# A change to a kernel

A Trainium2 kernel in Tile for eight cores. Each change is traced through the code before it is run; then its result is given, and at the end why.

## The inputs

From the reference program:

~~~python
D_MODEL = 1024
BATCH = 1
SEQ = 1024
DEPTH = 1
DEC_BATCH = 1
DEC_SEQ = 1024
PAST_LEN = 128
GRID_W = 64
D_ATTN = D_MODEL // 2
HEAD_DIM = 64
N_Q_HEADS = D_ATTN // HEAD_DIM
N_KV_HEADS = 2
Q_PER_KV = N_Q_HEADS // N_KV_HEADS
KV_WIDTH = N_KV_HEADS * HEAD_DIM
Q_BLOCK = 128
ROPE_THETA = 10000.0
ROPE_SECTION = HEAD_DIM // 2
QK_EPS = 1e-6
D_LRU = D_MODEL - D_ATTN
N_LRU_HEADS = 8
LRU_HEAD_DIM = D_LRU // N_LRU_HEADS
CONV_WIDTH = 4
CONV_LEFT = CONV_WIDTH // 2
LRU_C = 8.0
D_MIX = D_ATTN + D_LRU
D_IN_PROJ = D_ATTN + 2 * KV_WIDTH + 2 * D_LRU
N_GROUPS = 4
EXPERTS_PER_GROUP = 4
N_EXPERTS = N_GROUPS * EXPERTS_PER_GROUP
TOP_K = 2
D_EXPERT = 256
LN_EPS = 1e-5
DEEPNORM_ALPHA = (2.0 * DEPTH) ** 0.25
DEEPNORM_BETA = (8.0 * DEPTH) ** -0.25
kernel_name = 'hymba_rglru_axial_gqa_hmoe_encoder'
~~~

The reference program's inputs, by name, type and shape, before any split over the cores:

~~~text
x_prompt: bfloat16 [1, 1024, 1024]
x_sample: bfloat16 [1, 1024, 1024]
ln_in_g: bfloat16 [1024]
ln_in_b: bfloat16 [1024]
w_in: bfloat16 [1, 1024, 1792]
conv_w: bfloat16 [1, 4, 512]
conv_b: bfloat16 [1, 512]
lru_wa: bfloat16 [1, 2, 8, 64, 64]
lru_ba: bfloat16 [1, 2, 8, 64]
lru_wx: bfloat16 [1, 2, 8, 64, 64]
lru_bx: bfloat16 [1, 2, 8, 64]
lru_lambda: bfloat16 [1, 2, 512]
q_norm_g: bfloat16 [1, 64]
k_norm_g: bfloat16 [1, 64]
attn_out_g: bfloat16 [1, 512]
lru_out_g: bfloat16 [1, 512]
w_out: bfloat16 [1, 1024, 1024]
ln1_g: bfloat16 [1, 1024]
ln1_b: bfloat16 [1, 1024]
router_wg: bfloat16 [1, 1024, 4]
router_bg: bfloat16 [1, 4]
router_we: bfloat16 [1, 1024, 4, 4]
router_be: bfloat16 [1, 4, 4]
exp_w1: bfloat16 [1, 16, 1024, 256]
exp_w3: bfloat16 [1, 16, 1024, 256]
exp_w2: bfloat16 [1, 16, 256, 1024]
ln2_g: bfloat16 [1, 1024]
ln2_b: bfloat16 [1, 1024]
~~~

## The kernel

This version passes the check below. Parts that the changes do not touch are left out, as marked.

~~~python
from contextlib import ExitStack
import ml_dtypes
import numpy as np
import concourse.bass as bass
import concourse.libnrt as ln
import concourse.replica_groups as rg
from concourse import mybir
from concourse.libnrt import PhysicalAddress
BF = mybir.dt.bfloat16
F16 = mybir.dt.float16
U32 = mybir.dt.uint32
F32 = mybir.dt.float32
ACT = mybir.ActivationFunctionType
ALU = mybir.AluOpType
AX = mybir.AxisListType
GROUPS = [list(range(8))]
ALPHA = 2.0 ** 0.25
NCH = 3
def input_shard_spec():
    return {}
def _route_consts():
    p = np.arange(128)
# ... lines 23 to 28 left out
    ones = np.ones((128, 16))
    cf = np.concatenate([sel, tok, thr, iota, big, ones], 1).astype(np.float32)
    tri = (p[:, None] <= p[None, :]).astype(np.float32)
    one = np.ones((128, 128), np.float32)
    return cf, np.stack([tri, one], 1).astype(ml_dtypes.bfloat16)
def _targets(arm):
    r = arm.logical % 8
    base = arm.logical - r
    def phys(k):
        return PhysicalAddress.from_phys(ln.logical_to_physical_core_id(base + k, arm.node_id_4), arm.pa.node_id)
    t = phys(0)
    def mask(k):
        return rg.get_dma_mask_from_physical(phys(k).phys, t.phys)
    return r, t, mask
def _tables():
    S = 1024
    half = 16
    inv = 10000.0 ** (-np.arange(half, dtype=np.float64) / half)
    t = np.arange(S)
    ang_r = (t // 64)[:, None] * inv
    ang_c = (t % 64)[:, None] * inv
    cos = np.zeros((64, S))
    sin = np.zeros((64, S))
    for sec, a in ((0, ang_r), (1, ang_c)):
        for hf in range(2):
            r = slice(sec * 32 + hf * 16, sec * 32 + hf * 16 + 16)
            cos[r] = np.cos(a).T
            sin[r] = np.sin(a).T
    cs = np.stack([np.concatenate([cos, cos]), np.concatenate([sin, sin])], 1)
    rot = np.zeros((128, 128))
    for m in range(128):
# ... lines 60 to 62 left out
        else:
            rot[m - 16, m] = 1.0
    mats = np.zeros((128, 6, 128))
    mats[:, 0] = np.eye(128)
    mats[:, 1] = rot
    for h in range(2):
        mats[64 * h:64 * h + 64, 2, 64 * h:64 * h + 64] = 1.0 / 64
    for m in range(128):
        mats[m % 64, 3, m] = 1.0
        mats[:64, 4, m] = rot[:64, m % 64]
        mats[:64, 5, m] = 1.0 / 64
    return cs.astype(ml_dtypes.bfloat16), mats.astype(ml_dtypes.bfloat16)
def kernel(tc, ins, outs):
    nc = tc.nc
    cs_np, mats_np = _tables()
    cs_d = nc.inline_tensor(cs_np, "rope_tab")
    mats_d = nc.inline_tensor(mats_np, "const_mats")
    cf_np, rm_np = _route_consts()
    cf_d = nc.inline_tensor(cf_np, "route_cols")
    rm_d = nc.inline_tensor(rm_np, "route_mats")
    pid = nc.partition_id()
    j = pid // 2
    seq = pid % 2
    kvh = pid // 4
    es = ExitStack()
    with es:
        cst = es.enter_context(tc.sbuf_pool(name="cst", bufs=1))
        dram = es.enter_context(tc.tile_pool(name="drm", bufs=1, space=bass.MemoryType.DRAM))
        wp = es.enter_context(tc.sbuf_pool(name="wp", bufs=1))
        eab = ExitStack()
        ab = eab.enter_context(tc.sbuf_pool(name="ab", bufs=1))
        cc_ = eab.enter_context(tc.sbuf_pool(name="cp", bufs=1))
        ea = ExitStack()
        pA = ea.enter_context(tc.sbuf_pool(name="pA", bufs=1))
        wrk = ea.enter_context(tc.sbuf_pool(name="wA", bufs=2))
        xs = pA.tile([128, 8, 1024], BF, name="xs")
        xp_r = ins["x_prompt"][0].rearrange("(t p) d -> p t d", p=128)
        xq_r = ins["x_sample"][0].rearrange("(t p) d -> p t d", p=128)
        mats = cst.tile([128, 6, 128], BF, name="mats")
        vr = ab.tile([53, 128], BF, name="vr")
        row = lambda ap, n: ap.rearrange("(c p) -> c p", p=n)
        for q in range(4):
            sl = slice(2 * q, 2 * q + 2)
            nc.sync.dma_start(out=xs[:, sl, :], in_=xp_r[:, sl, :], cond=seq < 1)
            nc.sync.dma_start(out=xs[:, sl, :], in_=xq_r[:, sl, :], cond=seq > 0)
        nc.gpsimd.dma_start(out=mats[:], in_=mats_d[:])
        nc.gpsimd.dma_start(out=vr[0:8, :], in_=row(ins["ln_in_g"][:], 128))
        nc.gpsimd.dma_start(out=vr[8:16, :], in_=row(ins["ln_in_b"][:], 128))
        w_in = pA.tile([128, 8, 512], BF, name="w_in")
        wr = ins["w_in"][0].rearrange("(c p) n -> p c n", p=128)
        nc.sync.dma_start(out=w_in[:, :, 128:192], in_=wr[:, :, bass.ds(kvh * 64 + 512, 64)])
        nc.sync.dma_start(out=w_in[:, :, 192:256], in_=wr[:, :, bass.ds(kvh * 64 + 640, 64)])
        nc.sync.dma_start(out=w_in[:, :, 0:128], in_=wr[:, :, bass.ds(j * 128, 128)])
        nc.sync.dma_start(out=w_in[:, :, 256:384], in_=wr[:, :, bass.ds(j * 128 + 768, 128)])
        nc.sync.dma_start(out=w_in[:, :, 384:512], in_=wr[:, :, bass.ds(j * 128 + 1280, 128)])
        ident = mats[:, 0, :]
        ident32 = cst.tile([128, 128], F32, name="ident32")
        nc.gpsimd.dma_start(out=vr[35:36, 0:64], in_=ins["q_norm_g"][:, :])
# ... lines 121 to 124 left out
        nc.gpsimd.dma_start(out=vr[20:24, :], in_=row(ins["lru_out_g"][0], 128))
        nc.gpsimd.dma_start(out=vr[24:28, :], in_=ins["conv_w"][0][:, bass.ds(j * 128, 128)])
        nc.gpsimd.dma_start(out=vr[28:29, :], in_=ins["conv_b"][:, bass.ds(j * 128, 128)])
        nc.gpsimd.dma_start(out=vr[29:31, :], in_=ins["lru_ba"][0].rearrange("a h i -> a (h i)")[:, bass.ds(j * 128, 128)])
        nc.gpsimd.dma_start(out=vr[31:33, :], in_=ins["lru_bx"][0].rearrange("a h i -> a (h i)")[:, bass.ds(j * 128, 128)])
        nc.gpsimd.dma_start(out=vr[33:35, :], in_=ins["lru_lambda"][0][:, bass.ds(j * 128, 128)])
        nc.gpsimd.dma_start(out=vr[37:45, :], in_=row(ins["ln1_g"][0], 128))
        nc.gpsimd.dma_start(out=vr[45:53, :], in_=row(ins["ln1_b"][0], 128))
        cs = pA.tile([128, 2, 1024], BF, name="cs")
        nc.sync.dma_start(out=cs[:], in_=cs_d[:])
        lw = ab.tile([128, 4, 128], BF, name="lw")
        nc.gpsimd.memset(lw[:], 0.0)
        for k, nm in enumerate(("lru_wa", "lru_wx")):
            src = ins[nm][0].rearrange("a (g h) i o -> g i a h o", h=2)
            for h in range(2):
                nc.sync.dma_start(
                    out=lw[64 * h:64 * h + 64, 2 * k:2 * k + 2, 64 * h:64 * h + 64],
                    in_=src[bass.ds(j, 1), :, :, h, :].rearrange("g i a o -> (g i) a o"))
        xh = pA.tile([128, 2, 1024], BF, name="xh")
        nc.sync.dma_start(out=xh[0:64], in_=ins["x_prompt"][0].rearrange("(h t) d -> t h d", h=2)[bass.ds(pid * 64, 64)])
        nc.sync.dma_start(out=xh[64:128], in_=ins["x_sample"][0].rearrange("(h t) d -> t h d", h=2)[bass.ds(pid * 64, 64)])
        bcI = pA.tile([128, 2, 1024], BF, name="bcI")
        nc.sync.dma_start(out=bcI[:, 0, :], in_=ins["ln_in_g"][:].partition_broadcast(128))
        nc.sync.dma_start(out=bcI[:, 1, :], in_=ins["ln_in_b"][:].partition_broadcast(128))
        w_out = cc_.tile([128, 8, 1024], BF, name="w_out")
        nc.sync.dma_start(out=w_out[:], in_=ins["w_out"][0].rearrange("(c p) n -> p c n", p=128))
        rw = cst.tile([128, 8, 20], BF, name="rw")
        nc.sync.dma_start(out=rw[:, :, 0:4], in_=ins["router_wg"][0].rearrange("(c p) n -> p c n", p=128))
        nc.sync.dma_start(out=rw[:, :, 4:20], in_=ins["router_we"][0].rearrange("(c p) g e -> p c (g e)", p=128))
        rb = cst.tile([128, 20], BF, name="rb")
        nc.sync.dma_start(out=rb[:, 0:4], in_=ins["router_bg"][0].partition_broadcast(128))
        nc.sync.dma_start(out=rb[:, 4:20], in_=ins["router_be"][0].rearrange("g e -> (g e)").partition_broadcast(128))
        cf = cst.tile([128, 188], F32, name="cf")
        nc.sync.dma_start(out=cf[:], in_=cf_d[:])
        rm = cst.tile([128, 2, 128], BF, name="rm")
        nc.sync.dma_start(out=rm[:], in_=rm_d[:])
        bc = cst.tile([128, 4, 1024], BF, name="bc")
        for i, nm in enumerate(("ln1_g", "ln1_b", "ln2_g", "ln2_b")):
            nc.sync.dma_start(out=bc[:, i, :], in_=ins[nm][0].partition_broadcast(128))
        w13 = wp.tile([128, 4, 8, 512], BF, name="w13")
        w2 = wp.tile([128, 4, 2, 1024], BF, name="w2")
        for e in range(4):
            sl1 = lambda nm: ins[nm][0][bass.ds(j * 4 + e, 1)].rearrange("e (c p) n -> p (e c) n", p=128)
            nc.sync.dma_start(out=w13[:, e, :, 0:256], in_=sl1("exp_w1"))
            nc.sync.dma_start(out=w13[:, e, :, 256:512], in_=sl1("exp_w3"))
            nc.sync.dma_start(out=w2[:, e], in_=sl1("exp_w2"))
        eps5 = cst.tile([128, 1], F32, name="eps5")
        nc.vector.memset(eps5[:], 1e-5)
        eps6 = cst.tile([128, 1], F32, name="eps6")
        nc.vector.memset(eps6[:], 1e-6)
        RSQ = ACT.Abs_reciprocal_sqrt
        def ln_stats(pool, src, nm):
            st = pool.tile([128, 2, 6], F32, name=nm + "st")
            for q in range(2):
                nc.vector.bn_stats(out=st[:, q, :], in_=src[:, 512 * q:512 * q + 512])
            mv = pool.tile([128, 2], F32, name=nm + "mv")
            nc.vector.bn_aggr(out=mv[:], in_=st[:].rearrange("p a b -> p (a b)"))
            rs = pool.tile([128, 2], F32, name=nm + "rs")
            nc.scalar.activation(out=rs[:, 0:1], in_=mv[:, 1:2], func=RSQ, bias=eps5[:])
            nc.vector.tensor_scalar(out=rs[:, 1:2], in0=mv[:, 0:1], scalar1=rs[:, 0:1], scalar2=-1.0, op0=ALU.mult, op1=ALU.mult)
            return rs
        qraw = ab.tile([128, 1024], BF, name="qraw")
        kvr = ab.tile([128, 1024], BF, name="kvr")
        xl = ab.tile([128, 1028], BF, name="xl")
        yr = ab.tile([128, 1024], BF, name="yr")
        q0 = ab.tile([128, 1024], BF, name="q0")
        q1 = ab.tile([128, 1024], BF, name="q1")
        k0 = ab.tile([128, 1024], BF, name="k0")
        k1 = ab.tile([128, 1024], BF, name="k1")
        vaug = ab.tile([128, 8, 65], BF, name="vaug")
        hres = cc_.tile([128, 2, 1024], F32, name="hres")
# ... lines 196 to 202 left out
        V = cst.tile([128, 53], F32, name="V")
        vcol = lambda i: V[:, i:i + 1]
        with tc.psum_pool(name="psA", bufs=1) as pa:
            vt0 = pa.tile([128, 16], BF, name="vt0", tag="tr", bufs=2)
            nc.tensor.transpose(vt0[:], vr[0:16, :], ident[0:16, 0:16])
            nc.vector.tensor_copy(out=V[:, 0:16], in_=vt0[:])
            xn = xs
            hT = pA.tile([128, 8, 1024], BF, name="hT")
            rm4 = pA.tile([128, 3, 128], BF, name="rm4")
            cwd = ab.tile([128, 4, 128], BF, name="cwd")
            def rope(half, raw, rows, rotm, diag, onesm, d0, d1):
                sl = slice(512 * half, 512 * half + 512)
                sq = wrk.tile([128, 512], BF, name="sq")
                nc.scalar.activation(out=sq[0:rows], in_=raw[0:rows, sl], func=ACT.Square)
                ss = pa.tile([128, 512], F32, name="ss", tag="pj", bufs=6)
                nc.tensor.matmul(ss[:], lhsT=onesm[0:rows, :], rhs=sq[0:rows, :], start=True, stop=True)
                rst = wrk.tile([128, 512], F32, name="rst")
                nc.scalar.activation(out=rst[:], in_=ss[:], func=RSQ, bias=eps6[:])
                rc = wrk.tile([128, 512], BF, name="rc")
                nc.vector.tensor_tensor(out=rc[0:rows], in0=raw[0:rows, sl], in1=cs[0:rows, 0, sl], op=ALU.mult)
                rs_ = wrk.tile([128, 512], BF, name="rs_")
                nc.vector.tensor_tensor(out=rs_[0:rows], in0=raw[0:rows, sl], in1=cs[0:rows, 1, sl], op=ALU.mult)
                rt = pa.tile([128, 512], F32, name="rt", tag="pj", bufs=6)
                nc.tensor.matmul(rt[:], lhsT=diag[0:rows, :], rhs=rc[0:rows, :], start=True, stop=False)
                nc.tensor.matmul(rt[:], lhsT=rotm[0:rows, :], rhs=rs_[0:rows, :], start=False, stop=True)
                nc.vector.tensor_tensor(out=d0[0:64, sl], in0=rt[0:64], in1=rst[0:64], op=ALU.mult)
                nc.vector.tensor_tensor(out=d1[64:128, sl], in0=rt[64:128], in1=rst[64:128], op=ALU.mult)
            diag4 = pA.tile([128, 2, 128], BF, name="diag4")
            for half in range(2):
                mv = wrk.tile([128, 4, 2], F32, name="mvA")
                sm = wrk.tile([128, 2, 2], F32, name="smA")
                for t in range(4):
                    src = xs[:, 4 * half + t, :]
                    if t % 2 == 0:
                        st = wrk.tile([128, 2, 6], F32, name="stA")
                        for q in range(2):
                            nc.vector.bn_stats(out=st[:, q, :], in_=src[:, 512 * q:512 * q + 512])
                        nc.vector.bn_aggr(out=mv[:, t, :], in_=st[:].rearrange("p a b -> p (a b)"))
                    else:
                        jk = wrk.tile([128, 1024], BF, name="jk", bufs=1)
                        nc.scalar.activation(out=jk[:], in_=src, func=ACT.Identity, scale=1.0 / 1024, accum_out=mv[:, t, 0:1])
                        nc.scalar.activation(out=jk[:], in_=src, func=ACT.Square, scale=1.0 / 32, accum_out=sm[:, t // 2, 0:1])
                        nc.vector.tensor_scalar(out=sm[:, t // 2, 1:2], in0=mv[:, t, 0:1], scalar1=mv[:, t, 0:1], scalar2=None, op0=ALU.mult)
                        nc.vector.tensor_tensor(out=mv[:, t, 1:2], in0=sm[:, t // 2, 0:1], in1=sm[:, t // 2, 1:2], op=ALU.subtract)
                rs = wrk.tile([128, 4], F32, name="rsA")
                for p_ in range(2):
                    nc.scalar.activation(out=rs[:, 2 * p_:2 * p_ + 2], in_=mv[:, 2 * p_:2 * p_ + 2, 1], func=RSQ, bias=eps5[:])
                for t in range(4):
                    nc.vector.tensor_scalar(out=xn[:, 4 * half + t, :], in0=xs[:, 4 * half + t, :], scalar1=mv[:, t, 0:1], scalar2=rs[:, t:t + 1], op0=ALU.subtract, op1=ALU.mult)
                sl = slice(512 * half, 512 * half + 512)
                for c in range(8):
                    tp = pa.tile([128, 512], BF, name="tp", tag="tr", bufs=2)
                    for t in range(4):
                        nc.tensor.transpose(tp[:, 128 * t:128 * t + 128], xn[:, 4 * half + t, 128 * c:128 * c + 128], ident)
                    if c % 2 == 0:
                        nc.scalar.activation(out=hT[:, c, sl], in_=tp[:], func=ACT.Identity, scale=vcol(c), bias=vcol(8 + c))
                    else:
                        nc.vector.tensor_scalar(out=hT[:, c, sl], in0=tp[:], scalar1=vcol(c), scalar2=vcol(8 + c), op0=ALU.mult, op1=ALU.add)
                if half == 0:
                    vt1 = pa.tile([128, 53], BF, name="vt1", tag="tr", bufs=2)
                    nc.tensor.transpose(vt1[:], vr[:], ident[0:53, 0:53])
                    nc.vector.tensor_copy(out=V[:, 16:53], in_=vt1[:, 16:53])
                    for i, (src, g_) in enumerate(((1, 35), (4, 36))):
                        nc.vector.tensor_scalar(out=rm4[:, i, :], in0=mats[:, src, :], scalar1=vcol(g_), scalar2=None, op0=ALU.mult)
                    for i, (src, g_) in enumerate(((0, 35), (3, 36))):
                        nc.vector.tensor_scalar(out=diag4[:, i, :], in0=mats[:, src, :], scalar1=vcol(g_), scalar2=None, op0=ALU.mult)
                    for q in range(4):
                        nc.gpsimd.tensor_scalar(out=cwd[:, q, :], in0=ident, scalar1=vcol(24 + q), scalar2=None, op0=ALU.mult)
                for m in (1, 0, 2, 3):
                    pj = pa.tile([128, 512], F32, name="pj", tag="pj", bufs=6)
                    for c in range(8):
                        nc.tensor.matmul(pj[:], lhsT=w_in[:, c, 128 * m:128 * m + 128], rhs=hT[:, c, sl], start=c == 0, stop=c == 7)
                    if m == 0:
                        nc.scalar.copy(out=qraw[:, sl], in_=pj[:])
                    elif m == 1:
                        nc.vector.tensor_copy(out=kvr[:, sl], in_=pj[:])
                    elif m == 2:
                        nc.vector.tensor_copy(out=xl[:, 2 + 512 * half:2 + 512 * half + 512], in_=pj[:])
                    else:
                        nc.scalar.copy(out=yr[:, sl], in_=pj[:])
                rope(half, kvr, 64, rm4[:, 1, :], diag4[:, 1, :], mats[:, 5, :], k0, k1)
                rope(half, qraw, 128, rm4[:, 0, :], diag4[:, 0, :], mats[:, 2, :], q0, q1)
                vt = pa.tile([128, 4, 64], BF, name="vt", tag="tr", bufs=2)
                for t in range(4):
                    nc.tensor.transpose(vt[:, t, :], kvr[64:128, 512 * half + 128 * t:512 * half + 128 * t + 128], mats[64:128, 0, 64:128])
                nc.vector.tensor_copy(out=vaug[:, 4 * half:4 * half + 4, 0:64], in_=vt[:])
            nc.gpsimd.tensor_copy(out=ident32[:], in_=ident)
            nc.gpsimd.tensor_scalar(out=bcI[:, 1, :], in0=bcI[:, 1, :], scalar1=ALPHA, scalar2=None, op0=ALU.mult)
            for half in range(2):
                rs = ln_stats(wrk, xh[:, half, :], "lnH")
                nc.gpsimd.tensor_scalar(out=rs[:], in0=rs[:], scalar1=ALPHA, scalar2=None, op0=ALU.mult)
                nc.scalar.activation(out=hres[:, half, :], in_=xh[:, half, :], func=ACT.Identity, scale=rs[:, 0:1], bias=rs[:, 1:2])
                nc.gpsimd.tensor_tensor(out=hres[:, half, :], in0=hres[:, half, :], in1=bcI[:, 0, :], op=ALU.mult)
                nc.gpsimd.tensor_tensor(out=hres[:, half, :], in0=hres[:, half, :], in1=bcI[:, 1, :], op=ALU.add)
            for c in range(8):
                nc.gpsimd.tensor_scalar(out=w_out[:, c, :], in0=w_out[:, c, :], scalar1=vcol(16 + c), scalar2=None, op0=ALU.mult)
            Wg = cst.tile([128, 8, 20], F32, name="Wg")
            Wb = cst.tile([128, 8, 20], F32, name="Wb")
            for c in range(8):
                nc.gpsimd.tensor_scalar(out=Wg[:, c, :], in0=rw[:, c, :], scalar1=vcol(37 + c), scalar2=None, op0=ALU.mult)
                nc.gpsimd.tensor_scalar(out=Wb[:, c, :], in0=rw[:, c, :], scalar1=vcol(45 + c), scalar2=None, op0=ALU.mult)
        ea.close()
        eb = ExitStack()
        wrk = eb.enter_context(tc.sbuf_pool(name="wB", bufs=1, reuse_waits="tile"))
        mT = ab.tile([128, 2, 8, 2, 64], BF, name="mT")
        rT = [cc_.tile([128, 2, 8, 64], BF, name=f"rT{h}") for h in range(2)]
        with tc.psum_pool(name="psB", bufs=1, reuse_waits="tile") as pb:
            sp = cst.tile([128, 2], F32, name="sp")
            sp2 = cst.tile([128, 2], F32, name="sp2")
            lam = V[:, 33:35]
            nc.vector.tensor_scalar(out=sp[:], in0=lam, scalar1=-1.0, scalar2=None, op0=ALU.mult)
            nc.vector.tensor_tensor(out=sp2[:], in0=sp[:], in1=lam, op=ALU.max)
            nc.vector.tensor_scalar(out=sp[:], in0=sp[:], scalar1=0.0, scalar2=None, op0=ALU.max)
            nc.scalar.activation(out=sp2[:], in_=sp2[:], func=ACT.Exp, scale=-1.0)
            nc.scalar.activation(out=sp2[:], in_=sp2[:], func=ACT.Ln, bias=1.0)
            nc.vector.tensor_tensor(out=sp[:], in0=sp[:], in1=sp2[:], op=ALU.add)
            p4 = cst.tile([128, 2], F32, name="p4")
            n4 = cst.tile([128, 2], F32, name="n4")
            n8 = cst.tile([128, 2], F32, name="n8")
            nc.vector.tensor_scalar(out=p4[:], in0=sp[:], scalar1=4.0, scalar2=None, op0=ALU.mult)
            nc.vector.tensor_scalar(out=n4[:], in0=sp[:], scalar1=-4.0, scalar2=None, op0=ALU.mult)
            nc.vector.tensor_scalar(out=n8[:], in0=sp[:], scalar1=-8.0, scalar2=None, op0=ALU.mult)
            hb = cst.tile([128, 4], F32, name="hb")
            nc.vector.tensor_scalar(out=hb[:], in0=V[:, 29:33], scalar1=0.5, scalar2=None, op0=ALU.mult)
            yg = wrk.tile([128, 1024], BF, name="yg")
            xc = wrk.tile([128, 1024], BF, name="xc")
            pc = pb.tile([128, 1024], F32, name="pc", tag="s", bufs=3)
            for half in range(2):
                for q in range(4):
                    nc.tensor.matmul(pc[:, 512 * half:512 * half + 512], lhsT=cwd[:, q, :], rhs=xl[:, 512 * half + q:512 * half + q + 512], start=q == 0, stop=q == 3)
            nc.scalar.activation(out=xc[:], in_=pc[:], func=ACT.Identity, bias=vcol(28))
            nc.scalar.activation(out=yg[:], in_=yr[:], func=ACT.Gelu_apprx_tanh)
            ths, tis, tts, avs, a2s, ws, hs = [], [], [], [], [], [], []
            for d in range(2):
                th = wrk.tile([128, 1024], F32, name=f"th{d}")
                ti = wrk.tile([128, 1024], BF, name=f"ti{d}")
                for k, dst in ((0, th), (1, ti)):
                    pg = pb.tile([128, 1024], F32, name="pg", tag="s", bufs=3)
                    for half in range(2):
                        nc.tensor.matmul(pg[:, 512 * half:512 * half + 512], lhsT=lw[:, 2 * k + d, :], rhs=xc[:, 512 * half:512 * half + 512], start=True, stop=True)
                    nc.scalar.activation(out=dst[:], in_=pg[:], func=ACT.Tanh, scale=0.5, bias=hb[:, 2 * k + d:2 * k + d + 1])
                nc.gpsimd.tensor_tensor(out=ti[:], in0=ti[:], in1=xc[:], op=ALU.mult)
                nc.gpsimd.tensor_tensor(out=ti[:], in0=ti[:], in1=xc[:], op=ALU.add)
                ths.append(th)
                tis.append(ti)
            for d in range(2):
                tt = wrk.tile([128, 1024], BF, name=f"tt{d}")
                nc.scalar.activation(out=tt[:], in_=ths[d][:], func=ACT.Tanh, scale=p4[:, d:d + 1], bias=p4[:, d:d + 1])
                tts.append(tt)
            for d in range(2):
                a2 = wrk.tile([128, 1024], BF, name=f"a2{d}")
                nc.scalar.activation(out=a2[:], in_=ths[d][:], func=ACT.Exp, scale=n8[:, d:d + 1], bias=n8[:, d:d + 1])
                nc.vector.scalar_tensor_tensor(out=tts[d][:], in0=a2[:], scalar=1.0, in1=tts[d][:], op0=ALU.add, op1=ALU.mult)
            for d in range(2):
                av = ths[d]
                nc.scalar.activation(out=av[:], in_=ths[d][:], func=ACT.Exp, scale=n4[:, d:d + 1], bias=n4[:, d:d + 1])
            for d in range(2):
                nc.scalar.activation(out=tts[d][:], in_=tts[d][:], func=ACT.Sqrt, scale=0.25)
            for d in range(2):
                av, u = ths[d], tis[d]
                nc.vector.tensor_tensor(out=u[:], in0=u[:], in1=tts[d][:], op=ALU.mult)
                h_ = wrk.tile([128, 1024], F32, name=f"h{d}")
                if d == 0:
                    nc.vector.tensor_tensor_scan(out=h_[:], data0=av[:], data1=u[:], initial=0.0, op0=ALU.mult, op1=ALU.add)
                else:
                    nc.vector.tensor_tensor_scan(out=h_[:, ::-1], data0=av[:, ::-1], data1=u[:, ::-1], initial=0.0, op0=ALU.mult, op1=ALU.add)
                hs.append(h_)
            nc.gpsimd.tensor_tensor(out=hs[0][:], in0=hs[0][:], in1=hs[1][:], op=ALU.add)
            for half in range(2):
                nc.vector.tensor_tensor(out=mT[:, half, :, 1, :], in0=hs[0][:, 512 * half:512 * half + 512].rearrange("p (r t) -> p r t", r=8),
                                        in1=yg[:, 512 * half:512 * half + 512].rearrange("p (r t) -> p r t", r=8), op=ALU.mult)
            mx = ab.tile([128, 2, 8], BF, name="mx")
            def rowmax(half, h):
                rows = slice(0, 64) if h == 0 else slice(64, 128)
                qh, kh = (q0, k0) if h == 0 else (q1, k1)
                for t in range(4 * half, 4 * half + 4):
                    s1 = pb.tile([128, 1024], F32, name="s1", tag="s", bufs=3)
# ... lines 380 to 382 left out
                mr = pb.tile([1, 512], F32, name="mr", tag="tp", bufs=1)
# ... lines 384 to 387 left out
            for half in range(2):
                on = wrk.tile([128, 4, 128], BF, name=f"on{half}")
                for h in range(2):
                    rowmax(half, h)
                for h in range(2):
                    crow = slice(0, 65) if h == 0 else slice(0, 128)
                    qh, kh = (q0, k0) if h == 0 else (q1, k1)
                    pt = wrk.tile([128, 8, 512], BF, name="pt", bufs=2)
                    for kp in range(4):
                        st = pb.tile([128, 2, 512], F32, name="st", tag="s", bufs=3)
                        for q in range(2):
                            kt = 2 * kp + q
                            nc.tensor.matmul(st[:, q, :], lhsT=kh[crow, 128 * kt:128 * kt + 128], rhs=qh[crow, 512 * half:512 * half + 512], start=True, stop=True)
                        nc.scalar.activation(out=pt[:, 2 * kp:2 * kp + 2, :], in_=st[:], func=ACT.Exp, scale=0.125)
                    for t in range(4):
                        o = pb.tile([128, 65], F32, name="o", tag="o", bufs=1)
                        for kt in range(8):
                            nc.tensor.matmul(o[:], lhsT=pt[:, kt, 128 * t:128 * t + 128], rhs=vaug[:, kt, :], start=kt == 0, stop=kt == 7)
                        rc = wrk.tile([128, 1], F32, name="rco", bufs=2)
                        nc.vector.reciprocal(out=rc[:], in_=o[:, 64:65])
                        nc.vector.tensor_scalar(out=on[:, t, 64 * h:64 * h + 64], in0=o[:, 0:64], scalar1=rc[:], scalar2=None, op0=ALU.mult)
                tpo = pb.tile([128, 4, 128], BF, name="tpo", tag="tp", bufs=1)
# ... lines 410 to 417 left out
        nrow = [cc_.tile([128, 1024], BF, name=f"nrow{h}") for h in range(2)]
        flg = cst.tile([128, 2, 8], F32, name="flg")
        aF = cst.tile([128, 8, 2, 8], F32, name="aF")
        hall = dram.tile([2, 8, 128, 1024], BF, name="hall")
        one_c = cst.tile([128, 1], BF, name="one_c")
        nc.vector.memset(one_c[:], 1.0)
        one32 = cst.tile([128, 128], F32, name="one32")
        nc.gpsimd.memset(one32[:], 1.0)
        sC = eb.enter_context(tc.sbuf_pool(name="sC", bufs=2, reuse_waits="tile"))
        with tc.psum_pool(name="psC", bufs=1, reuse_waits="tile") as pp:
            cb = pp.tile([128, 2, 20], F32, name="cb", tag="lg", bufs=1)
# ... lines 429 to 431 left out
            csb = cst.tile([128, 2, 20], F32, name="csb")
            nc.vector.tensor_copy(out=csb[:, 0, :], in_=cb[:, 0, :])
            nc.vector.tensor_tensor(out=csb[:, 1, :], in0=cb[:, 1, :], in1=rb[:], op=ALU.add)
            def bcast_rows(cc, half):
                inc = cc.remote_dma_broadcast_einops(hall[half], nrow[half][:], remote_sem=cc.sems[0], repeat="R p f -> S R p f")
                cc.wait_inc(cc.sems[0], inc, acquire=[hall[half]])
            for half in range(2):
                r_ = rT[half]
                sqm = sC.tile([128, 2, 8, 64], BF, name="sqm")
                nc.vector.tensor_tensor(out=sqm[:], in0=r_[:], in1=r_[:], op=ALU.mult)
                ssp = pp.tile([128, 2], F32, name="ssp", tag="m", bufs=1)
# ... lines 443 to 447 left out
                rr = sC.tile([128, 2], F32, name="rr")
                nc.scalar.activation(out=rr[:], in_=ssp[:], func=RSQ, scale=1.0 / 512, bias=eps5[:])
                m1 = sC.tile([128, 1024], F32, name="m1")
                for a in (1, 0):
                    po = pp.tile([128, 1024], F32, name=f"po{a}", tag=f"po{a}", bufs=1)
# ... lines 453 to 456 left out
                tp = pp.tile([128, 8, 128], F32, name="tpc", tag="tr", bufs=1)
                m1T = sC.tile([128, 8, 128], F32, name="m1T", bufs=1)
# ... lines 459 to 465 left out
                lg = pp.tile([128, 20], F32, name="lg", tag="lg", bufs=1)
                for c in range(8):
                    nc.tensor.matmul(lg[:], lhsT=m1T[:, c, :], rhs=Wg[:, c, :], start=c == 0, stop=c == 7)
                L = sC.tile([128, 20], F32, name="L")
                nc.vector.scalar_tensor_tensor(out=L[:], in0=csb[:, 0, :], scalar=rs[:, 1:2], in1=csb[:, 1, :], op0=ALU.mult, op1=ALU.add)
                nc.vector.scalar_tensor_tensor(out=L[:], in0=lg[:], scalar=rs[:, 0:1], in1=L[:], op0=ALU.mult, op1=ALU.add)
                gm = sC.tile([128, 4], F32, name="gm")
                nc.vector.reduce_max(out=gm[:, 0:1], in_=L[:, 0:4], axis=AX.X, negate=True)
                ge = sC.tile([128, 4], F32, name="ge")
# ... lines 475 to 477 left out
                es_ = sC.tile([128, 4, 4], F32, name="es_")
                nc.vector.tensor_tensor(out=es_[:], in0=L[:, 4:20].rearrange("p (g e) -> p g e", g=4), in1=oh.unsqueeze(2).to_broadcast([128, 4, 4]), op=ALU.mult)
                el = sC.tile([128, 4], F32, name="el")
                nc.vector.reduce_sum(out=el[:], in_=es_[:].rearrange("p g e -> p e g"), axis=AX.X)
                nc.vector.reduce_max(out=gm[:, 2:3], in_=el[:], axis=AX.X, negate=True)
                t1_ = sC.tile([128, 4], F32, name="t1_")
# ... lines 484 to 486 left out
                ee = sC.tile([128, 4], F32, name="ee")
                nc.scalar.activation(out=ee[:], in_=el[:], func=ACT.Exp, bias=gm[:, 2:3])
                sm = sC.tile([128, 1], F32, name="sm")
# ... lines 490 to 505 left out
        recv = cm.tile([128, 8, NCH, 1024], BF, name="recv")
        ridx = cm.tile([128, 8, 8], U32, name="ridx")
# ... lines 508 to 513 left out
        gidx = cm.tile([128, 8], U32, name="gidx")
        sidx = cm.tile([128, 8], U32, name="sidx")
        with tc.psum_pool(name="psR", bufs=1, reuse_waits="tile") as pr:
            selm = cm.tile([128, 1], F32, name="selm")
            nc.vector.tensor_copy(out=selm[:], in_=sel_c[:, bass.ds(seq, 1)])
            mk = cm.tile([128, 2, 8, 1], BF, name="mk")
            nc.vector.tensor_scalar(out=mk[:], in0=aF[:].rearrange("p r h g -> p h r g")[:, :, :, bass.ds(j, 1)], scalar1=selm[:], scalar2=None, op0=ALU.mult)
            mkf = mk[:].rearrange("p h r g -> p (h r g)")
            cum = pr.tile([128, 2, 16], F32, name="cum")
            nc.tensor.matmul(cum[:, 0, :], lhsT=rm[:, 0, :], rhs=mkf, start=True, stop=True)
            nc.tensor.matmul(cum[:, 1, :], lhsT=rm[:, 1, :], rhs=mkf, start=True, stop=True)
            inc_ = cm.tile([128, 16], F32, name="inc_")
            nc.vector.tensor_tensor_scan(out=inc_[:], data0=ones_c, data1=cum[:, 1, :], initial=0.0, op0=ALU.mult, op1=ALU.add)
            pos = cm.tile([128, 16], F32, name="pos")
# ... lines 528 to 530 left out
            ge_ = cm.tile([128, 16, 9], F32, name="ge_")
            nc.vector.tensor_tensor(out=ge_[:], in0=pos[:].unsqueeze(2).to_broadcast([128, 16, 9]), in1=thr_c.unsqueeze(1).to_broadcast([128, 16, 9]), op=ALU.is_ge)
            ai = cm.tile([128, 16], F32, name="ai")
            nc.vector.reduce_sum(out=ai[:], in_=ge_[:, :, 1:9], axis=AX.X)
            bp = cm.tile([128, 16], F32, name="bp")
            nc.vector.scalar_tensor_tensor(out=bp[:], in0=ai[:], scalar=-128.0, in1=pos[:], op0=ALU.mult, op1=ALU.add)
            nc.vector.tensor_scalar(out=bp[:], in0=bp[:], scalar1=4096.0, scalar2=None, op0=ALU.add)
            oha = cm.tile([128, 16, 8], F32, name="oha")
            nc.vector.tensor_tensor(out=oha[:], in0=ge_[:, :, 0:8], in1=ge_[:, :, 1:9], op=ALU.subtract)
            rhs = cm.tile([128, 16, 6, 8], F16, name="rhs")
            tk = tok_c.rearrange("p (c k) -> p c k", k=2)
            eev = cm.tile([128, 2, 8, 4], F32, name="eev")
# ... lines 543 to 547 left out
            ohb = cm.tile([128, 16, 128], F16, name="ohb")
            lst = pr.tile([128, 48], F32, name="lst")
# ... lines 550 to 553 left out
            gsl = cm.tile([128, 4, 8], F32, name="gsl")
            nc.scalar.mul(gsl[:].rearrange("p e a -> p (e a)"), lst[:, 16:48], 0.5)
            zz = cm.tile([128, 8], F32, name="zz")
# ... lines 557 to 559 left out
        xg = [cm.tile([128, 1024], BF, name=f"xg{a}") for a in range(NCH)]
# ... lines 561 to 563 left out
        with tc.psum_pool(name="psM", bufs=1, reuse_waits="tile") as pm:
            def ffn(a, x, out):
                h1 = wrk.tile([128, 1024], BF, name="h1r")
# ... lines 567 to 569 left out
                tp = pm.tile([128, 8, 128], BF, name="tpx", tag="tp", bufs=1)
                for c in range(8):
                    nc.tensor.transpose(tp[:, c, :], x[:, 128 * c:128 * c + 128], ident)
                xT = wrk.tile([128, 8, 128], BF, name="xT")
                nc.vector.tensor_copy(out=xT[:], in_=tp[:])
                gd = wrk.tile([128, 4, 128], BF, name="gd")
                for e in range(4):
                    nc.vector.tensor_scalar(out=gd[:, e, :], in0=ident, scalar1=gsl[:, e, a:a + 1], scalar2=None, op0=ALU.mult)
                gp = pm.tile([128, 512], F32, name="gp", tag="gp", bufs=1)
                nc.tensor.matmul(gp[:], lhsT=onesm, rhs=gd[:].rearrange("p e t -> p (e t)"), start=True, stop=True)
                gb = wrk.tile([128, 4, 1, 128], F32, name="gb")
                nc.scalar.copy(out=gb[:].rearrange("p e o t -> p (e o t)"), in_=gp[:])
                y = pm.tile([128, 1024], F32, name="y", tag="y", bufs=2)
                for e in range(4):
                    ph = pm.tile([128, 4, 128], F32, name="ph", tag="ph", bufs=2)
# ... lines 585 to 587 left out
                    sg = wrk.tile([128, 2, 128], F32, name="sg")
# ... lines 589 to 591 left out
                    hid = wrk.tile([128, 2, 128], BF, name="hid")
# ... lines 593 to 597 left out
                m2 = wrk.tile([128, 1024], F32, name="m2", bufs=1)
                nc.vector.scalar_tensor_tensor(out=m2[:], in0=x[:, 0:1024], scalar=ALPHA, in1=y[:], op0=ALU.mult, op1=ALU.add)
                rs = ln_stats(wrk, m2, "ln2")
                m3 = wrk.tile([128, 1024], BF, name="m3", bufs=1)
# ... lines 602 to 604 left out
            fin = [cm.tile([128, 1024], BF, name=f"fin{a}") for a in range(NCH)]
            def scatter(a, done):
                for r in range(8):
                    i_ = nc.gpsimd.indirect_dma_start(out=outs[r % 2][0], out_offset=bass.IndirectOffsetOnAxis(ap=ridx[:, r, a:a + 1], axis=0),
                                                 in_=recv[:, r, a, :], in_offset=None, bounds_check=1023, oob_is_err=False)
                    for o_ in done:
                        tc.declare_no_dep(i_.ins, o_.ins, reason="rows are disjoint")
                    done.append(i_)
# ... lines 613 to 629 left out
~~~

## The check

Each version is built for the chip and then run in the instruction-level simulator with its race detector on. The run must end, and the outputs must be finite and agree with the reference within bounds. A version can fail by a data race, a semaphore race, a deadlock, NaN or inf, wrong values, a read of memory that it has not written, or a refusal by the build. The simulator fills memory that was never written with NaN and refuses most reads of bytes that still belong to an earlier tile. Tile gives a tile its slot at its first write; tiles of one tag take their slots in the order in which the code first writes them, while other ready work may be reordered; a deadlock over slots is found when the kernel is built.

## Change 1, to the kernel above

~~~diff
--- before.py
+++ after.py
@@ -101,20 +101,26 @@
         mats = cst.tile([128, 6, 128], BF, name="mats")
         vr = ab.tile([53, 128], BF, name="vr")
         row = lambda ap, n: ap.rearrange("(c p) -> c p", p=n)
-        for q in range(4):
-            sl = slice(2 * q, 2 * q + 2)
-            nc.sync.dma_start(out=xs[:, sl, :], in_=xp_r[:, sl, :], cond=seq < 1)
-            nc.sync.dma_start(out=xs[:, sl, :], in_=xq_r[:, sl, :], cond=seq > 0)
-        nc.gpsimd.dma_start(out=mats[:], in_=mats_d[:])
+        kp = tc.keep_in_program_order
+        nc.scalar.dma_start(out=mats[:], in_=mats_d[:])
+        for lo, hi in ((0, 2), (2, 4), (4, 8)):
+            sl = slice(lo, hi)
+            i_ = nc.sync.dma_start(out=xs[:, sl, :], in_=xp_r[:, sl, :], cond=seq < 1)
+            k_ = kp(nc.scalar.dma_start(out=xs[:, sl, :], in_=xq_r[:, sl, :], cond=seq > 0))
+            tc.declare_no_dep(k_.ins, i_.ins, reason="only one of the two runs")
+            if lo:
+                kp(i_)
+        lam = ab.tile([128, 2], BF, name="lam")
+        nc.gpsimd.dma_start(out=lam[:], in_=ins["lru_lambda"][0].rearrange("a c -> c a")[bass.ds(j * 128, 128), :])
         nc.gpsimd.dma_start(out=vr[0:8, :], in_=row(ins["ln_in_g"][:], 128))
         nc.gpsimd.dma_start(out=vr[8:16, :], in_=row(ins["ln_in_b"][:], 128))
         w_in = pA.tile([128, 8, 512], BF, name="w_in")
         wr = ins["w_in"][0].rearrange("(c p) n -> p c n", p=128)
-        nc.sync.dma_start(out=w_in[:, :, 128:192], in_=wr[:, :, bass.ds(kvh * 64 + 512, 64)])
-        nc.sync.dma_start(out=w_in[:, :, 192:256], in_=wr[:, :, bass.ds(kvh * 64 + 640, 64)])
-        nc.sync.dma_start(out=w_in[:, :, 0:128], in_=wr[:, :, bass.ds(j * 128, 128)])
-        nc.sync.dma_start(out=w_in[:, :, 256:384], in_=wr[:, :, bass.ds(j * 128 + 768, 128)])
-        nc.sync.dma_start(out=w_in[:, :, 384:512], in_=wr[:, :, bass.ds(j * 128 + 1280, 128)])
+        kp(nc.sync.dma_start(out=w_in[:, :, 128:192], in_=wr[:, :, bass.ds(kvh * 64 + 512, 64)]))
+        kp(nc.sync.dma_start(out=w_in[:, :, 192:256], in_=wr[:, :, bass.ds(kvh * 64 + 640, 64)]))
+        kp(nc.sync.dma_start(out=w_in[:, :, 0:128], in_=wr[:, :, bass.ds(j * 128, 128)]))
+        kp(nc.sync.dma_start(out=w_in[:, :, 256:384], in_=wr[:, :, bass.ds(j * 128 + 768, 128)]))
+        kp(nc.sync.dma_start(out=w_in[:, :, 384:512], in_=wr[:, :, bass.ds(j * 128 + 1280, 128)]))
         ident = mats[:, 0, :]
         ident32 = cst.tile([128, 128], F32, name="ident32")
         nc.gpsimd.dma_start(out=vr[35:36, 0:64], in_=ins["q_norm_g"][:, :])
@@ -131,43 +137,43 @@
         nc.gpsimd.dma_start(out=vr[37:45, :], in_=row(ins["ln1_g"][0], 128))
         nc.gpsimd.dma_start(out=vr[45:53, :], in_=row(ins["ln1_b"][0], 128))
         cs = pA.tile([128, 2, 1024], BF, name="cs")
-        nc.sync.dma_start(out=cs[:], in_=cs_d[:])
+        kp(nc.sync.dma_start(out=cs[:], in_=cs_d[:]))
         lw = ab.tile([128, 4, 128], BF, name="lw")
         nc.gpsimd.memset(lw[:], 0.0)
         for k, nm in enumerate(("lru_wa", "lru_wx")):
             src = ins[nm][0].rearrange("a (g h) i o -> g i a h o", h=2)
             for h in range(2):
-                nc.sync.dma_start(
+                kp(nc.sync.dma_start(
                     out=lw[64 * h:64 * h + 64, 2 * k:2 * k + 2, 64 * h:64 * h + 64],
-                    in_=src[bass.ds(j, 1), :, :, h, :].rearrange("g i a o -> (g i) a o"))
+                    in_=src[bass.ds(j, 1), :, :, h, :].rearrange("g i a o -> (g i) a o")))
         xh = pA.tile([128, 2, 1024], BF, name="xh")
-        nc.sync.dma_start(out=xh[0:64], in_=ins["x_prompt"][0].rearrange("(h t) d -> t h d", h=2)[bass.ds(pid * 64, 64)])
-        nc.sync.dma_start(out=xh[64:128], in_=ins["x_sample"][0].rearrange("(h t) d -> t h d", h=2)[bass.ds(pid * 64, 64)])
+        kp(nc.sync.dma_start(out=xh[0:64], in_=ins["x_prompt"][0].rearrange("(h t) d -> t h d", h=2)[bass.ds(pid * 64, 64)]))
+        kp(nc.sync.dma_start(out=xh[64:128], in_=ins["x_sample"][0].rearrange("(h t) d -> t h d", h=2)[bass.ds(pid * 64, 64)]))
         bcI = pA.tile([128, 2, 1024], BF, name="bcI")
-        nc.sync.dma_start(out=bcI[:, 0, :], in_=ins["ln_in_g"][:].partition_broadcast(128))
-        nc.sync.dma_start(out=bcI[:, 1, :], in_=ins["ln_in_b"][:].partition_broadcast(128))
+        kp(nc.sync.dma_start(out=bcI[:, 0, :], in_=ins["ln_in_g"][:].partition_broadcast(128)))
+        kp(nc.sync.dma_start(out=bcI[:, 1, :], in_=ins["ln_in_b"][:].partition_broadcast(128)))
         w_out = cc_.tile([128, 8, 1024], BF, name="w_out")
-        nc.sync.dma_start(out=w_out[:], in_=ins["w_out"][0].rearrange("(c p) n -> p c n", p=128))
+        kp(nc.sync.dma_start(out=w_out[:], in_=ins["w_out"][0].rearrange("(c p) n -> p c n", p=128)))
         rw = cst.tile([128, 8, 20], BF, name="rw")
-        nc.sync.dma_start(out=rw[:, :, 0:4], in_=ins["router_wg"][0].rearrange("(c p) n -> p c n", p=128))
-        nc.sync.dma_start(out=rw[:, :, 4:20], in_=ins["router_we"][0].rearrange("(c p) g e -> p c (g e)", p=128))
+        kp(nc.sync.dma_start(out=rw[:, :, 0:4], in_=ins["router_wg"][0].rearrange("(c p) n -> p c n", p=128)))
+        kp(nc.sync.dma_start(out=rw[:, :, 4:20], in_=ins["router_we"][0].rearrange("(c p) g e -> p c (g e)", p=128)))
         rb = cst.tile([128, 20], BF, name="rb")
-        nc.sync.dma_start(out=rb[:, 0:4], in_=ins["router_bg"][0].partition_broadcast(128))
-        nc.sync.dma_start(out=rb[:, 4:20], in_=ins["router_be"][0].rearrange("g e -> (g e)").partition_broadcast(128))
+        kp(nc.sync.dma_start(out=rb[:, 0:4], in_=ins["router_bg"][0].partition_broadcast(128)))
+        kp(nc.sync.dma_start(out=rb[:, 4:20], in_=ins["router_be"][0].rearrange("g e -> (g e)").partition_broadcast(128)))
         cf = cst.tile([128, 188], F32, name="cf")
-        nc.sync.dma_start(out=cf[:], in_=cf_d[:])
+        kp(nc.sync.dma_start(out=cf[:], in_=cf_d[:]))
         rm = cst.tile([128, 2, 128], BF, name="rm")
-        nc.sync.dma_start(out=rm[:], in_=rm_d[:])
+        kp(nc.sync.dma_start(out=rm[:], in_=rm_d[:]))
         bc = cst.tile([128, 4, 1024], BF, name="bc")
         for i, nm in enumerate(("ln1_g", "ln1_b", "ln2_g", "ln2_b")):
-            nc.sync.dma_start(out=bc[:, i, :], in_=ins[nm][0].partition_broadcast(128))
+            kp(nc.sync.dma_start(out=bc[:, i, :], in_=ins[nm][0].partition_broadcast(128)))
         w13 = wp.tile([128, 4, 8, 512], BF, name="w13")
         w2 = wp.tile([128, 4, 2, 1024], BF, name="w2")
         for e in range(4):
             sl1 = lambda nm: ins[nm][0][bass.ds(j * 4 + e, 1)].rearrange("e (c p) n -> p (e c) n", p=128)
-            nc.sync.dma_start(out=w13[:, e, :, 0:256], in_=sl1("exp_w1"))
-            nc.sync.dma_start(out=w13[:, e, :, 256:512], in_=sl1("exp_w3"))
-            nc.sync.dma_start(out=w2[:, e], in_=sl1("exp_w2"))
+            kp(nc.sync.dma_start(out=w13[:, e, :, 0:256], in_=sl1("exp_w1")))
+            kp(nc.sync.dma_start(out=w13[:, e, :, 256:512], in_=sl1("exp_w3")))
+            kp(nc.sync.dma_start(out=w2[:, e], in_=sl1("exp_w2")))
         eps5 = cst.tile([128, 1], F32, name="eps5")
         nc.vector.memset(eps5[:], 1e-5)
         eps6 = cst.tile([128, 1], F32, name="eps6")
@@ -183,6 +189,20 @@
             nc.scalar.activation(out=rs[:, 0:1], in_=mv[:, 1:2], func=RSQ, bias=eps5[:])
             nc.vector.tensor_scalar(out=rs[:, 1:2], in0=mv[:, 0:1], scalar1=rs[:, 0:1], scalar2=-1.0, op0=ALU.mult, op1=ALU.mult)
             return rs
+        sp = cst.tile([128, 2], F32, name="sp")
+        sp2 = cst.tile([128, 2], F32, name="sp2")
+        nc.vector.tensor_scalar(out=sp[:], in0=lam[:], scalar1=-1.0, scalar2=None, op0=ALU.mult)
+        nc.vector.tensor_tensor(out=sp2[:], in0=sp[:], in1=lam[:], op=ALU.max)
+        nc.vector.tensor_scalar(out=sp[:], in0=sp[:], scalar1=0.0, scalar2=None, op0=ALU.max)
+        nc.scalar.activation(out=sp2[:], in_=sp2[:], func=ACT.Exp, scale=-1.0)
+        nc.scalar.activation(out=sp2[:], in_=sp2[:], func=ACT.Ln, bias=1.0)
+        nc.vector.tensor_tensor(out=sp[:], in0=sp[:], in1=sp2[:], op=ALU.add)
+        p4 = cst.tile([128, 2], F32, name="p4")
+        n4 = cst.tile([128, 2], F32, name="n4")
+        n8 = cst.tile([128, 2], F32, name="n8")
+        nc.vector.tensor_scalar(out=p4[:], in0=sp[:], scalar1=4.0, scalar2=None, op0=ALU.mult)
+        nc.vector.tensor_scalar(out=n4[:], in0=sp[:], scalar1=-4.0, scalar2=None, op0=ALU.mult)
+        nc.vector.tensor_scalar(out=n8[:], in0=sp[:], scalar1=-8.0, scalar2=None, op0=ALU.mult)
         qraw = ab.tile([128, 1024], BF, name="qraw")
         kvr = ab.tile([128, 1024], BF, name="kvr")
         xl = ab.tile([128, 1028], BF, name="xl")
@@ -307,21 +327,6 @@
         mT = ab.tile([128, 2, 8, 2, 64], BF, name="mT")
         rT = [cc_.tile([128, 2, 8, 64], BF, name=f"rT{h}") for h in range(2)]
         with tc.psum_pool(name="psB", bufs=1, reuse_waits="tile") as pb:
-            sp = cst.tile([128, 2], F32, name="sp")
-            sp2 = cst.tile([128, 2], F32, name="sp2")
-            lam = V[:, 33:35]
-            nc.vector.tensor_scalar(out=sp[:], in0=lam, scalar1=-1.0, scalar2=None, op0=ALU.mult)
-            nc.vector.tensor_tensor(out=sp2[:], in0=sp[:], in1=lam, op=ALU.max)
-            nc.vector.tensor_scalar(out=sp[:], in0=sp[:], scalar1=0.0, scalar2=None, op0=ALU.max)
-            nc.scalar.activation(out=sp2[:], in_=sp2[:], func=ACT.Exp, scale=-1.0)
-            nc.scalar.activation(out=sp2[:], in_=sp2[:], func=ACT.Ln, bias=1.0)
-            nc.vector.tensor_tensor(out=sp[:], in0=sp[:], in1=sp2[:], op=ALU.add)
-            p4 = cst.tile([128, 2], F32, name="p4")
-            n4 = cst.tile([128, 2], F32, name="n4")
-            n8 = cst.tile([128, 2], F32, name="n8")
-            nc.vector.tensor_scalar(out=p4[:], in0=sp[:], scalar1=4.0, scalar2=None, op0=ALU.mult)
-            nc.vector.tensor_scalar(out=n4[:], in0=sp[:], scalar1=-4.0, scalar2=None, op0=ALU.mult)
-            nc.vector.tensor_scalar(out=n8[:], in0=sp[:], scalar1=-8.0, scalar2=None, op0=ALU.mult)
             hb = cst.tile([128, 4], F32, name="hb")
             nc.vector.tensor_scalar(out=hb[:], in0=V[:, 29:33], scalar1=0.5, scalar2=None, op0=ALU.mult)
             yg = wrk.tile([128, 1024], BF, name="yg")
~~~

### Trace

1. The hunks, in order.
 - Hunk 1a: `kp = tc.keep_in_program_order`; the `mats` load moves from the gpsimd queue to the scalar queue.
 - Hunk 1b: `xs` is loaded in three chunks (0,2), (2,4), (4,8) instead of four. The prompt copy stays on sync and the sample copy moves to scalar, with `declare_no_dep` between the two.
 - Hunk 1c: a new tile `lam` [128, 2] BF in pool `ab` is filled by a gpsimd DMA from `lru_lambda`.
 - Hunk 1d and hunk 2: every remaining sync load is wrapped in `kp(...)`, with operands unchanged.
 - Hunk 3: `sp`, `sp2`, `p4`, `n4`, `n8` (pool `cst`) and their arithmetic move before phase A and read `lam[:]`.
 - Hunk 4: the old block in phase B, with `lam = V[:, 33:35]`, is removed. No PSUM bank or PSUM tag changes.

2. Chunk coverage of `xs`. Trip 1 has `sl` 0:2, trip 2 has 2:4, trip 3 has 4:8. Together they are indices 0 to 7 once each, the full second dim of `xs` [128, 8, 1024]. The source views `xp_r[:, sl, :]` and `xq_r[:, sl, :]` use the same slice, so last-trip shapes are [128, 4, 1024] on both sides. Nothing in `xs` is left unwritten on a core where one of the pair runs.

3. Does exactly one of the pair run? `seq = pid % 2` is 0 or 1. For pid 0, `seq < 1` holds and `seq > 0` does not; for pid 1 it is reversed; pid 6 behaves as 0 and pid 7 as 1. The two copies of a chunk never both move data on one core, so dropping their mutual edge leaves no two real writes to the same bytes.

4. Does a reader of `xs` still wait for both copies? On pid 0 the data comes from `i_` on sync, while the later writer in the code is `k_` on scalar. The first reader is `nc.vector.bn_stats(out=st[:, q, :], in_=src[:, 512 * q:512 * q + 512])` with `src = xs[:, 0, :]`. Before the change, a wait on the second copy implied the first, because the second was ordered behind it and on one queue. Now that chain is cut: a wait on `k_` alone says nothing about `i_`, which sits on another queue. The Trainium skill (DMA: Bandwidth & Descriptors) states that nothing orders DMAs across engines except the completion semaphore.
 So the reader must hold edges to both. The declared pair is (`k_.ins`, `i_.ins`) only; no reader is named in it, and the read-after-write overlap with `i_` stays a real overlap. Reader dependencies are built from each tile's access history, and a write that was not ordered after `i_` does not properly shadow it. Whether the history keeps `i_` live after the undeclared order is builder behaviour that the printed lines do not settle. This remains the main risk: if it is dropped, the even cores read `xs` with nothing ordering the read.

5. In-place writes to `xs`. `xn = xs`, and `nc.vector.tensor_scalar(out=xn[:, 4 * half + t, :], in0=xs[...])` overwrites after the statistics. For half 0 it touches chunks 1 and 2; for half 1, chunk 3. These writes also overlap `i_` and `k_`, and they follow `rs`, which follows the statistics reads. Their order rests on the same edges as step 4 and adds no separate hole.

6. `mats` on the scalar queue. The source is `mats_d`, built by `mats.astype(ml_dtypes.bfloat16)`, and the tile is BF, so it is a plain copy with no cast. The skill's DMA page restricts casts to the gpsimd path; a plain copy is legal from ACT. Readers such as `nc.tensor.transpose(vt0[:], vr[0:16, :], ident[0:16, 0:16])` read `mats`, whose sole writer is this DMA. The tile is created above the call. Closed.

7. `cond=seq > 0` on scalar. Each engine has its own stream and needs the value of `seq` there. It derives from `nc.partition_id()`, and printed code already uses it from sync (`cond=`), gpsimd (`bass.ds(j * 128, 128)`) and vector (`sel_c[:, bass.ds(seq, 1)]`). Bass lowers such expressions to register operations per engine, so scalar differs in nothing printed.

8. Can `kp` create a cycle? Kept sync order runs: `xs` chunks 2 and 3, `w_in`, `cs`, `lw`, `xh`, and so on to `w2`. Those writes go to fresh single-use tiles, so the data waits are few. The one visible cross-engine wait is `lw`: `nc.gpsimd.memset(lw[:], 0.0)` precedes the four `lw` DMAs. The gpsimd stream before that memset holds only DMAs into `lam` and `vr`, none waiting on sync. Kept scalar order is the three `k_` copies, all into fresh `xs`. The first `i_` is unkept, since `if lo` is false for 0; it has no predecessor and can issue at any time. No loop closes.

9. Does `kp` return its argument? `k_.ins` is read after `k_ = kp(nc.scalar.dma_start(...))`. If it returned nothing, the build would stop there; the printed lines do not define it. The bare `kp(i_)` is consistent with either.

10. Is `kp` rebound before its last call? `for kp in range(4):` in attention makes it an integer, but every printed call is in the load section, which runs earlier. Closed by position.

11. `lam` shape and values. `ins["lru_lambda"][0]` is [2, 512], as the retained load into `vr[33:35, :]` shows. `"a c -> c a"` gives [512, 2], and the slice at j*128 gives [128, 2]: for j = 0 rows 0 to 127, j = 1 rows 128 to 255, j = 3 rows 384 to 511. Element (p, d) is lambda[d, j*128 + p]. The old `V[:, 33:35]` was the transpose of rows 33 and 34, which is the same element, carried through BF as well. The last dim of the source steps 512 elements, so it becomes one descriptor per element: 256 runs of 2 bytes. The skill's DMA page calls this slow, not illegal; 256 is far below any descriptor limit it names. Whether the builder objects to a stepped source, the Trainium skill does not say.

12. The moved arithmetic. `nc.vector.tensor_scalar(out=sp[:], in0=lam[:], ...)` reads BF SBUF and writes F32; `tensor_tensor(... in0=sp[:], in1=lam[:], op=ALU.max)` mixes F32 and BF, both starting at partition 0 and computed in fp32. Negation and max of BF values are exact, so `sp` is unchanged: max(-x, 0) + ln(1 + exp(-|x|)). `sp2` is written before each in-place activation. The immediates and the `bias=1.0` form are carried over unchanged.

13. Later users. `p4[:, d:d + 1]`, `n8`, `n4` in phase B live in `cst`, which is open throughout. `hb` still reads `V[:, 29:33]`, written by the `vt1` copy. Printed code has no other reader of the old `lam` view.

14. Space and neighbours. Only `lam` is new, 4 bytes of data per partition; the `cst` tiles keep size and count. On scalar, the Exp and Ln now come before the RSQ activations; each function has its table load placed in the build, so only load time changes. They wait for the `lam` DMA on gpsimd, which waits on nothing from scalar.

15. Weighing. The arithmetic, shapes, names and queues hold. The riskiest access is the `bn_stats` read of `xs` on even cores, covered by the edge to `i_` that `declare_no_dep(k_.ins, i_.ins, ...)` does not name. Should that edge be lost, a data race there would be met first; a refusal over the stepped `lam` source ranks behind. The version is expected to pass.

Verdict before the run: it passes the check (chance of passing: 72 in 100).

### Result

The version failed with a data race.

~~~text
concourse.bass_interp.WorkerRaceCondition: Worker process crashed during simulation: 3 (exit code 1), 5 (exit code 1), 7 (exit code 1)
Worker 3 raised bass_rust.RaceCondition: Single-core race (core 2)
READ(xs_121) without proper synchronization with prior op WRITE(xs_121) that updates DMAHW1_88 to 16, but this READ only waited on DMAHW1_88 >= 0. The prior op is SDMA packets on HWDGE queue of SP (qSPDynamicHW) engines 0,1,2,3,4,5,6,7,8,9,10,11,12,13,14,15 (#0 on engine 0).
Prior Instruction I-125 :  SP DMACopy out=[dt.bfloat16@xs_121_set:[[8192, 128], [1024, 2], [1, 1024]], R64[SP_bcreg0_lo:SP_bcreg0_hi]] in=[dt.bfloat16@x_prompt_set:R[SP_tmp_8368][[1024, 128], [131072, 2], [1, 1024]], R64[SP_bcreg0_lo:SP_bcreg0_hi]] queue=qSPDynamicHW mode=Copy oob_is_err=False cce_op=AluOpType.bypass single_packet=False ant_dge_precooked=True  update:S[DMAHW1_88]+=16 layer=timed_kernel
Current Instruction I-249 : DVE BNStats wait:S[DMAHW2_88]>=16 out=[dt.float32@stA_248_set:[[12, 128], [1, 6]]] in=[dt.bfloat16@xs_121_set:[[8192, 128], [1, 512]]]  layer=timed_kernel
Prior Instruction Traceback:
File "kernel.py", line 108, in kernel
i_ = nc.sync.dma_start(out=xs[:, sl, :], in_=xp_r[:, sl, :], cond=seq < 1)
Current Instruction Traceback:
File "kernel.py", line 259, in kernel
nc.vector.bn_stats(out=st[:, q, :], in_=src[:, 512 * q:512 * q + 512])
~~~

## Trying a fix

Step 4 names this fault. The undeclared edge leaves `bn_stats` (I-249) waiting only for DMAHW2_88 >= 16; I-125, the sync copy on core 2, raises DMAHW1_88 to 16 unwaited. The repair restores `i_` before the scalar copy, which covers every `xs` reader.

~~~diff
--- before.py
+++ after.py
@@ -107,8 +107,7 @@
             sl = slice(lo, hi)
             i_ = nc.sync.dma_start(out=xs[:, sl, :], in_=xp_r[:, sl, :], cond=seq < 1)
-            k_ = kp(nc.scalar.dma_start(out=xs[:, sl, :], in_=xq_r[:, sl, :], cond=seq > 0))
-            tc.declare_no_dep(k_.ins, i_.ins, reason="only one of the two runs")
             if lo:
                 kp(i_)
+            kp(nc.scalar.dma_start(out=xs[:, sl, :], in_=xq_r[:, sl, :], cond=seq > 0))
         lam = ab.tile([128, 2], BF, name="lam")
         nc.gpsimd.dma_start(out=lam[:], in_=ins["lru_lambda"][0].rearrange("a c -> c a")[bass.ds(j * 128, 128), :])
~~~

The overlapping writes give the scalar copy a wait on the sync copy, so the readers' existing wait on the scalar copy covers both. A skipped copy must still take its wait and raise its count, as it already had to in the first version. Moving `kp(i_)` up makes the kept order agree with the restored edge, should it span queues; no sync load depends on the data of a scalar load. The remaining risk is a later fault that the early race hid. Chance of passing: 87 in 100.

The patched version passed the check.

The pass confirms that ordering the two copies of a chunk closes the race; the patched version was not run on a chip. The patch cures the fault with more order than the readers need: each scalar copy waits for the full count of the sync copy of its chunk, so the two copies of a chunk are no longer independent. The sample copy stays on scalar. Moving `kp(i_)` was not tested alone, so its need is unproven.

## Why change 1 failed

A wait on the last writer covers an earlier writer of the same bytes on another queue only while the last one is itself ordered behind it. Before the change the overlap of the two sync copies supplied that order. On a chip the fault is real: the Trainium skill's DMA page says that only the full completion count means the data has landed, so even cores could read stale `xs`.

The trace in hindsight. Step 4 found the exact place, then left it as builder behaviour "that the printed lines do not settle", and step 15 forecast a pass over it. Both copies take the same `xs[:, sl, :]`, so `k_` is a full last writer, and no added line gives a reader its own wait on `i_`. Step 4's sentence that a write not ordered after `i_` "does not properly shadow it" is false, as the run shows; step 15's "covered by the edge to `i_`" repeats the error. Step 3 is right that the two copies never both write, but that says nothing about the reader. Step 5 correctly saw the in-place `tensor_scalar` resting on the same edges; the restored order covers it too. The refusal feared in step 15 over the stepped `lru_lambda` source did not occur: the failing version reached simulation, and the patched version keeps that load.

To carry over. When `declare_no_dep` is put between two DMA writers of the same bytes, check that every later reader or overwriter is still ordered after the earlier writer, by its own wait or through another instruction that waited. That the two are mutually exclusive orders neither before the reader.
